# A change to a kernel

A Trainium2 kernel in raw Bass. Each change is traced through the code before it is run; then its result is given, and at the end why.

## The inputs

From the reference program:

~~~python
D_MODEL = 1024
BATCH = 1
SEQ = 512
DEPTH = 1
HEAD_DIM = 64
A_GROUPS = ((128, 1), (512, 4), (2048, 16))
A_HEADS = 4
B_Q_HEADS = 8
B_KV_HEADS = 2
B_GROUP = B_Q_HEADS // B_KV_HEADS
B_WINDOW = 128
C_HEADS = 4
X_HEADS = 4
MEM_LEN = 256
D_FF = -(-8 * D_MODEL // (3 * 256)) * 256
NUM_BUCKETS = 32
MAX_DISTANCE = 2048
BLOCK = 128
N_A_BIAS = len(A_GROUPS) * A_HEADS
N_BIAS_HEADS = N_A_BIAS + B_Q_HEADS
FGATE_BIAS = 3.0
NEG_INF = -1e30
LN_EPS = 1e-5
ALPHA = (2 * DEPTH) ** 0.25
BETA = (8 * DEPTH) ** -0.25
IN_SPLITS = (
    len(A_GROUPS) * A_HEADS * HEAD_DIM,
    len(A_GROUPS) * A_HEADS * HEAD_DIM,
    len(A_GROUPS) * A_HEADS * HEAD_DIM,
    B_Q_HEADS * HEAD_DIM,
    B_KV_HEADS * HEAD_DIM,
    B_KV_HEADS * HEAD_DIM,
    C_HEADS * HEAD_DIM,
    C_HEADS * HEAD_DIM,
    C_HEADS * HEAD_DIM,
    C_HEADS,
    3 * D_MODEL,
)
IN_WIDTH = sum(IN_SPLITS)
SPLIT_POINTS = [int(p) for p in np.cumsum(IN_SPLITS)[:-1]]
~~~

The reference program's inputs, by name, type and shape:

~~~text
x: float32 [1, 512, 1024]
mem: float32 [1, 256, 1024]
w_in: float32 [1, 1024, 6916]
b_in: float32 [1, 6916]
attn_sinks: float32 [1, 8]
w_branch_a: float32 [1, 256, 1024]
w_branch_b: float32 [1, 512, 1024]
w_branch_c: float32 [1, 256, 1024]
w_mix_out: float32 [1, 1024, 1024]
ln1_g: float32 [1, 1024]
ln1_b: float32 [1, 1024]
w_xq: float32 [1, 1024, 256]
w_xkv: float32 [1, 1024, 512]
w_xo: float32 [1, 256, 1024]
ln2_g: float32 [1, 1024]
ln2_b: float32 [1, 1024]
w_ffn_in: float32 [1, 1024, 5632]
w_ffn_out: float32 [1, 2816, 1024]
ln3_g: float32 [1, 1024]
ln3_b: float32 [1, 1024]
rel_bias: float32 [32, 20]
~~~

## The kernel

This version passes the check below. Parts that the changes do not touch are left out, as marked.

~~~python
from contextlib import ExitStack
import numpy as np
import concourse.bass as bass
from concourse import mybir
from concourse.alu_op_type import AluOpType as ALU
F32 = mybir.dt.float32
F32R = mybir.dt.float32r
BF16 = mybir.dt.bfloat16
ACT = mybir.ActivationFunctionType
P = 128
D = 1024
SEQ = 512
# ... lines 13 to 16 left out
N_AH, N_G = 4, 3
# ... lines 18 to 69 left out
PG = 31
PM = PG + 8
# ... lines 72 to 81 left out
FRONT = ([("piece", 18), ("scores", 0), ("piece", 19), ("scores", 1), ("piece", 20), ("scores", 2), ("piece", 21),
          ("scores", 3), ("piece", 22), ("piece", 23), ("piece", 24), ("forward", 0), ("piece", 25), ("piece", 26),
# ... lines 84 to 123 left out
    order += [("P1", -1), ("P4", -2), ("P3", -2), ("P6", -1), ("P5", -1), ("P7", -1), ("P2", -1), ("P4", -1), ("P3", -1)]
    for i in range(1, N_PAIR):
        for n in range(3 * i - 3, 3 * i):
            inner = n > 3 * i - 3
            order.append(("P1", n))
            if inner:
                order.append(("P4", n - 1))
            order.append(("P5", n))
            if inner:
                order.append(("P3", n - 1))
            order += [("P6", n), ("P2", n), ("P7", n)]
        n = 3 * i - 1
        order += [("K0", 2 * i), ("K4", 2 * i), ("P4", n), ("P3", n), ("K0", 2 * i + 1), ("K4", 2 * i + 1)]
    return order
GATE_OP = {key: m for m, key in enumerate(gate_products_in_order())}
N_GATE_OPS = len(GATE_OP)
N_GATE_BLOCK = 3 * (N_PAIR - 1)
GATE_HALVES = (N_HEAD_BLOCK // 2 + (N_GATE_BLOCK + 1) // 2, N_HEAD_BLOCK // 2 + N_GATE_BLOCK // 2)
def out_op(kind, k):
    return N_DEEP * OUT_PRODUCTS.index(kind) + k
def counted(p):
    if p >= PO + T_FIRST:
        return p - 2 * N_BLOCK - (T_FIRST - N_FIRST)
    return p if p < PO else p - 2 * N_BLOCK
def band_at(t):
    return 0 if t == 0 else P + (t - 1) * 256
# ... lines 150 to 156 stand in the diff
    return [([own[0], prev[1], own[1], prev[2]], [(0, 0, 256, 0), (1, 256, 256, 128)]),
            ([own[2], prev[3], own[3]], [(2, 0, 256, 256), (3, 256, 128, 384)])]
def head_units(h):
    base = 2048 * h
    return ([("A0", h, 0, 0, 128, base), ("A0", h, 1, 128, 256, base + 128)],
            [("A0", h, 2, 0, 256, base + 384), ("A0", h, 3, 256, 256, base + 640)],
            [("A1", h, s, s * P, P, base + 896 + s * P) for s in range(TT)],
            [("A2", h, s, s * P, P, base + 1408 + s * P) for s in range(TT)])
def make_jobs():
    jobs = []
    for h in range(N_AH):
        base, pair, part = 2048 * h, h - h % 2, h % 2
        even, odd = head_units(pair), head_units(pair + 1)
        banks = [even[2 * part], odd[2 * part], even[2 * part + 1], odd[2 * part + 1]]
        g0 = band_groups(base)
        groups = [(g0[0][0], g0[0][1], "A0", h, True, False), (g0[1][0], g0[1][1], "A0", h, False, True)]
        for at, kind, b0, first in ((1, "A1", 896, True), (3, "A2", 1408, False)):
            groups.insert(at, ([base + b0 + s * P for s in range(TT)], [(s, s * P, P, s * P) for s in range(TT)],
                               kind, h, first, not first))
        jobs.append((banks, groups, sum(head_units(h), [])))
    for pair in range(N_BH // 2):
        banks, groups = [[], [], [], []], []
        for i in range(2):
            h, base = 2 * pair + i, 2048 * pair + 1024 * i
            banks[i] = [("B", h, 0, 0, 128, base), ("B", h, 1, 128, 256, base + 128)]
            banks[2 + i] = [("B", h, 2, 0, 256, base + 384), ("B", h, 3, 256, 256, base + 640)]
# ... lines 183 to 212 left out
    order, split = [], PVBC
# ... lines 214 to 220 left out
def side_work(jobs):
    side = [[] for _ in range(N_GROUP_PAIRS)]
    for j in range(4, N_SELF):
        first = 2 * j - 7 if j < 8 else C_SCORES_AT[j - 8]
# ... lines 225 to 227 left out
def build_layer(nc, A, out):
    JOBS = make_jobs() + make_cross_jobs()
    SIDE = side_work(JOBS)
    N_JOB = len(JOBS)
    units_before, groups_before = [0], [0]
    for banks, groups, _ in JOBS:
        units_before.append(units_before[-1] + sum(map(len, banks)))
        groups_before.append(groups_before[-1] + len(groups))
    bank_list = [(j, b) for j, (banks, _, _) in enumerate(JOBS) for b in range(len(banks))]
# ... lines 237 to 243 left out
    for j, (_, groups, _) in enumerate(JOBS):
        if groups[0][2] == "C":
            if j % 2 == 0:
                group_list += [(jj, g) for g in range(len(groups)) for jj in (j, j + 1)]
        else:
            group_list += [(j, g) for g in range(len(groups))]
    assert groups_before[N_SELF] == 2 * N_GROUP_PAIRS
# ... lines 251 to 265 left out
    N_OUT = FIRST_X // 2
    out_begin = [min(n for n in acc_of if acc_of[n] == 2 * k) // 2 for k in range(N_OUT)]
    out_end = [max(acc_end[2 * k], acc_end[2 * k + 1]) // 2 for k in range(N_OUT)]
# ... lines 269 to 283 left out
    with ExitStack() as ctx:
# ... lines 285 to 364 left out
            prob = sb("prob", [P, 4, 2048], F32, st)
# ... lines 366 to 473 left out
        proj_out = sem("proj_out")
        score_ps = sem("score_ps")
        neg_ready, exp_done, rsum_ready = sem("neg_ready"), sem("exp_done"), sem("rsum_ready")
        prob_dve, prob_pool = sem("prob_dve"), sem("prob_pool")
        esink_done = sem("esink_done")
        pt_ps, pt_act, pt_dve, av_done = sem("pt_ps"), sem("pt_act"), sem("pt_dve"), sem("av_done")
# ... lines 480 to 513 left out
        branch_in = sem("branch_in")
        gx_whole, gx_sum, gx_hi, gx_lo = sem("gx_whole"), sem("gx_sum"), sem("gx_hi"), sem("gx_lo")
        g_t1_done, g_t2_done, g_t3_done, g_t4_done = sem("g_t1_done"), sem("g_t2_done"), sem("g_t3_done"), sem("g_t4_done")
        g_hi, g_lo, g_prod = sem("g_hi"), sem("g_lo"), sem("g_prod")
        g_seed, g_u2, g_u3, g_c22, g_c12 = sem("g_seed"), sem("g_u2"), sem("g_u3"), sem("g_c22"), sem("g_c12")
        sig_left, sig_second = sem("sig_left"), sem("sig_second")
        stored = sem("stored")
        def stat_col(kind, h, t):
            if kind == "X":
                return 48 + h * TT + t
            return {"B": 0, "C": 32}[kind] + h * TT + t
        POOL_SCALES = (1, 3)
        def prob_at(kind, at, cols):
            return (probx if kind == "X" else prob)[:, at // 2048, at % 2048:at % 2048 + cols]
        def scale_units(j):
            for kind, h, t, _, cols, at in JOBS[j][2]:
                if kind == "A0":
                    f = factor[:, t, 0, h:h + 1]
                else:
                    f = factor_s[:, 0 if kind == "A1" else 1, t, h:h + 1]
                yield prob_at(kind, at, cols), f
        def scaled_before(j):
            return sum(len(JOBS[k][2]) for k in range(j + 1) if (k in POOL_SCALES) == (j in POOL_SCALES))
        def scaled_for(j, g):
            after = len(JOBS[j][2]) - (3, 8, 8, 12)[g]
            return scaled_before(j) - after
# ... lines 540 to 546 stand in the diff
            i = n - groups_before[N_SELF]
            return (4, 5, 0, 1, 6, 7, 4, 5)[i] if i >= 0 else 4 + n % 2
        X_RECIP = (2, 7)
        def turned_probs(n):
            i = n - groups_before[N_SELF]
            if i >= PT_SLOTS:
                return probx[:, 0, 512 * (i - PT_SLOTS):512 * (i - PT_SLOTS) + 512]
            return (ptx if i >= 0 else pt)[:, n % PT_SLOTS, :]
        def acc_half(kind, h):
            i = (h + (kind in ("A1", "A2"))) % 2
            return slice(64 * i, 64 * i + 64)
        def pt_count(n):
            first_x = groups_before[N_SELF]
            if n >= first_x + PT_SLOTS:
                return pt_act, first_x // 2 + n - first_x - PT_SLOTS + 1
            if n >= first_x:
                return pt_dve, first_x // 2 + n - first_x + 1
            return (pt_act, pt_dve)[n % 2], n // 2 + 1
        def split_slot(p):
            for first, n, hi, lo in ((PM + 2, 4, x_hi, x_lo), (PKX, 2, k_hi, k_lo), (PXQ, 2, c_hi, c_lo), (PXO + 1, 1, k_hi, k_lo)):
                if first <= p < first + n:
                    return hi[:, p - first, :], lo[:, p - first, :]
            if p == PXO:
                return c_hi[:, 2, :], c_lo[:, 2, :]
            if PF + 2 <= p < PF + 4:
                return c_hi[:, PF + 3 - p, :], c_lo[:, PF + 3 - p, :]
# ... lines 573 to 587 left out
        def x_sum(j, part):
            if j == 4:
                return (xt_hi, xt_lo)[part][:, 0:4, 256:512]
            return quarter(((s1_hi, s1_lo), (s2_hi, s2_lo), (s3_hi, s3_lo))[j - 1][part])
        def left_operand(kind, part):
            x = (xt_hi, xt_lo)[part]
# ... lines 594 to 599 left out
            return x_sum({"P5": 1, "P6": 2, "P7": 3, "P3": 4}[kind], part)
# ... lines 601 to 616 left out
        def op_slot(m, part):
            w = (w_hi, w_lo)[part][(m + 2) % 4 // 2]
# ... lines 619 to 638 left out
        def head_sum(j, part):
            if part:
                return HEAD_LOW[j - 1]
            return quarter(a4_hi) if j == 4 else quarter(a_hi[:, j - 1, :])
        def gate_sum(j, part):
            if j == 4:
                return (xt_hi, xt_lo)[part][:, 0:4, HI]
            return quarter(((gs1_hi, gs1_lo), (s2_hi, s2_lo), (gs3_hi, gs3_lo))[j - 1][part])
        def gate_left(kind, n, part):
            x = (xt_hi, xt_lo)[part]
# ... lines 649 to 654 left out
            return (head_sum if n < 0 else gate_sum)({"P5": 1, "P6": 2, "P7": 3, "P3": 4}[kind], part)
        def raw_of(n):
            return n % 2 if n >= 0 else (n + 1) % 2
        def gate_slot(n, m, part):
            at = m + 2 if n < 0 else m
            w = (w_hi, w_lo)[part][at % 4 // 2]
# ... lines 661 to 697 left out
        def h_left(kind, part):
            h = (h_hi, h_lo)[part]
# ... lines 700 to 710 left out
            return {"P5": (g1_hi, g1_lo), "P7": (g3_hi, g3_lo)}[kind][part][:, :, :]
# ... lines 712 to 718 left out
        def out_slot(m, part):
            return (w_hi, w_lo)[part][1 - m % 4 // 2][:, 512 * (m % 2):512 * (m % 2) + 512]
# ... lines 721 to 817 left out
        def _(sp):
# ... lines 819 to 879 left out
            for q in range(4):
                sp.wait_ge(lo_done, PG + 2 * q - 2)
# ... lines 882 to 893 left out
            for i in range(1, N_PAIR):
                for n in range(3 * i - 3, 3 * i):
                    if n == 0:
                        sp.wait_ge(lo_done, PG + 6)
                    elif n == 1:
                        sp.wait_ge(lo_done, PG + 8)
# ... lines 900 to 974 left out
        def _(pool):
# ... lines 976 to 1027 left out
            def scale_probs(j):
                for v, f in scale_units(j):
                    pool.tensor_scalar(v, v, f, None, ALU.mult).then_inc(prob_pool, 1)
            pool.wait_ge(factor_ready, 2)
            for j in POOL_SCALES:
                scale_probs(j)
            def widen(k):
                kind, h, _ = acc_kind[2 * k]
# ... lines 1036 to 1084 left out
        def _(act):
            def split(p):
                c = chunk_of(p)
                act.wait_ge(raw_in[c % 2], arrive_at[c])
                if p == PO:
                    act.wait_ge(prod_done, PRODUCT["P5", LAST] + 1)
                elif PO < p < PO + 3:
                    act.wait_ge(prod_done, PRODUCT["P7", LAST] + 1 if p == PO + 1 else len(PRODUCT))
                elif p == PO + T_FIRST:
                    act.wait_ge(out_prod, out_op("P6", N_DEEP))
                elif p == PO + T_FIRST + 1:
                    act.wait_ge(right_lo, out_op("P5", N_DEEP))
                elif p == PO + T_FIRST + 2:
                    act.wait_ge(piece_done, counted(PO + N_FIRST - 1) + 1)
                elif p == PO + T_FIRST + 3:
                    act.wait_ge(right_lo, out_op("P1", N_DEEP))
                elif p > PO + T_FIRST + 3:
                    act.wait_ge(out_prod, out_op("P4", 2 * (p - PO - T_FIRST - 3)))
                elif PVBC <= p < PVBC + 2:
                    act.wait_ge(g_prod, GATE_OP["P2" if p == PVBC else "P3", -1] + 1)
                elif p >= 2:
                    act.wait_ge(piece_done, counted(slot_spent(p)) if p < PO else counted(slot_spent(p) + 2) - 2)
                src, hi, _ = raw_piece(p)
                act.copy(hi, src).then_inc(hi_done, pieces_counted(p))
# ... lines 1109 to 1120 left out
            def exps(j, b):
                units = JOBS[j][0][b]
                first = bank_units_end[(j, b)] - len(units)
                for u, (kind, h, t, _, cols, at) in enumerate(units):
                    if kind[0] == "A":
                        g = int(kind[1])
                        nm, dn = stat_a[:, t, g, 0, h:h + 1], stat_a[:, t, g, 1, h:h + 1]
                    else:
                        c = stat_col(kind, h, t)
                        nm, dn = nmax[:, c:c + 1], psum_[:, c:c + 1]
                    act.wait_ge(neg_ready, first + u + 1)
                    v = prob_at(kind, at, cols)
                    act.activation(v, v, ACT.Exp, bias=nm, scale=-1.0, accum_out=dn).then_inc(exp_done, 1)
                if kind == "B" and b >= 2:
                    act.activation(esink[:, h * TT:(h + 1) * TT], nmax[:, h * TT:(h + 1) * TT], ACT.Exp,
                                   bias=sink[:, h:h + 1]).then_inc(esink_done, 1)
            def pt_drain(n):
                if pt_count(n)[0] is pt_act:
                    j, g = group_list[n]
                    act.wait_ge(pt_ps, n + 1)
                    if PT_SLOTS <= n < groups_before[N_SELF] + PT_SLOTS:
                        act.wait_ge(av_done, n - PT_SLOTS + 1)
                    w = P * len(JOBS[j][1][g][0])
                    act.copy(turned_probs(n)[:, 0:w], ps[:, turn_bank(n), 0:w]).then_inc(pt_act, 1)
            def first_part(k):
                act.wait_ge(av_done, acc_end[2 * k] + 1)
                half_ = acc_half("A0", k)
                act.copy(qk[half_, k // 2, :], ps[half_, acc_bank(2 * k), :]).then_inc(acc_act, 1)
            def recip_copy(k):
                act.wait_ge(recip_ps, k - N_AH + 1)
                act.wait_ge(acc_dve, k - 1)
                act.copy(qk[:, T_RECIP + k % 2, :], ps[:, recip_bank(k), :]).then_inc(recip_out, 1)
# ... lines 1153 to 1172 left out
            def gate_round(kind, n):
# ... lines 1174 to 1187 left out
                else:
                    act.wait_ge(piece_done, PG + 7 if first < 2 else PG + 8)
# ... lines 1190 to 1197 left out
            def gate_u2(n):
                act.wait_ge(g_prod, GATE_OP["P6", n] + 1)
                if 2 - N_HEAD_BLOCK <= n < 0:
                    act.wait_ge(proj_out, PQA + 2 * (block_no(n) - 1))
# ... lines 1202 to 1263 left out
            act.copy(one_hot_b[:, 0:SEG_N], one_hot[:, :]).then_inc(one_hot_ready, 1)
            split(PV0)
            for j in (1, 2, 3, 4):
                act.wait_ge(gx_sum, 4)
                act.copy(head_sum(j, 0), HEAD_SUMS[j - 1]).then_inc(gx_hi, 1)
            split(PV0 + 1)
            head_blocks()
            for what, n in front_for_splitters():
                if what == "split":
                    if n != AMID_SCORES:
                        split(n)
                elif what == "scores":
                    for b in range(len(JOBS[n][0])):
                        exps(n, b)
                        if (n, b) == (N_AH - 1, 1):
                            split(AMID_SCORES)
                elif what == "piece":
                    if n == 22:
                        act.wait_ge(abs_ready, 1)
                        act.activation(fl[:, 1, :, :], fl[:, 0, :, :], ACT.Exp).then_inc(act_f, 1)
                        act.wait_ge(act_f, 1)
                        act.activation(fl[:, 2, :, :], fl[:, 1, :, :], ACT.Ln, bias=1.0).then_inc(act_f, 1)
                elif what == "turns":
                    pt_drain(n)
                elif what == "forward":
                    act.wait_ge(diff_ready, 1)
# ... lines 1290 to 1306 stand in the diff
                out_hi(m)
            act.wait_ge(o_ab_lo, N_OUT_AB)
            act.wait_ge(o_lo_done, KT - N_OUT_AB)
            def sigmoid(dst, src, i, br, b):
                col = 30 + 8 * br + 2 * i + b
                return act.activation(dst, src, ACT.Sigmoid, bias=bias_t[:, col:col + 1])
            def plain_sigmoid(q):
                act.wait_ge(piece_done, PG + q + 1)
                sigmoid(sg[:, q, :], ps[:, q, :], 0, q // 2, q % 2).then_inc(sig_done, 1)
            def gate_sum_round(j, at):
                act.wait_ge(gx_sum, 4 + at)
                if j == 4:
                    act.wait_ge(piece_done, PG + 6)
                act.copy(gate_sum(j, 0), (GS1, GS2, GS3, GS4)[j - 1]).then_inc(gx_hi, 1)
            def sigmoid_left(n):
                i, br = n // 3 + 1, n % 3
                act.wait_ge(g_prod, GATE_OP["P2", n] + 1)
                act.wait_ge(merged_even, i)
                sigmoid(sg[:, 2 * br, LO], gate_a(n), i, br, 0).then_inc(sig_left, 1)
            def sigmoid_right(n):
                i, br = n // 3 + 1, n % 3
                act.wait_ge(g_prod, GATE_OP["P4", n] + 1)
                sigmoid(sg[:, 2 * br, HI], gate_c(n), i, br, 0).then_inc(sig_left, 1)
            def sigmoid_second(n):
                i, br = n // 3 + 1, n % 3
                act.wait_ge(g_c22, block_no(n) + 1)
# ... lines 1333 to 1387 left out
            for q in range(7):
                if q:
                    split(PG + q + 1)
# ... lines 1391 to 1441 left out
            for b in range(4):
                exps(N_SELF, b)
            for b in range(4):
                exps(N_SELF + 1, b)
            split(PF)
            for g in range(PT_SLOTS):
                pt_drain(gx + PT_SLOTS + g)
# ... lines 1449 to 1636 left out
        def _(dve):
# ... lines 1638 to 1644 left out
            def rest_of(p):
                dve.wait_ge(hi_done, counted(p) + 1)
                src, hi, lo = raw_piece(p)
                dve.tensor_tensor(lo, src, f32(hi), ALU.subtract).then_inc(lo_done, pieces_counted(p))
# ... lines 1649 to 1670 left out
            def drain_piece(p):
                if p == PV0 + 1:
                    dve.wait_ge(piece_done, p + 1)
                    for b in range(2):
                        dve.tensor_tensor(va[:, 2 * b:2 * b + 2, 0:256], ps[:, b, :].rearrange("p (t c) -> p t c", t=2),
                                          bv[:, 0:256].unsqueeze(1).broadcast_to([P, 2, 256]), ALU.add).then_inc(proj_out, 1)
                elif p == PV12 + 3:
                    dve.wait_ge(piece_done, p + 1)
                    for t in range(TT):
                        dve.tensor_tensor(va[:, t, 256:768], ps[:, 2 + t, :], bv[:, 256:768], ALU.add).then_inc(proj_out, 1)
                elif p == PVBC + 3:
                    dve.wait_ge(piece_done, p + 1)
                    for t in (3, 0, 1, 2):
                        dve.tensor_tensor(vbc[:, t, :], ps[:, 4 + t, 0:VBC_N], bv[:, 768:768 + VBC_N], ALU.add).then_inc(proj_out, 1)
                    dve.wait_ge(proj_out, 18 + 4)
                    dve.scalar_tensor_tensor(out=fl[:, 0, :, :], in0=vbc[:, :, 384:388], scalar=-1.0,
                                             in1=vbc[:, :, 384:388], op0=ALU.mult, op1=ALU.min).then_inc(abs_ready, 1)
                elif PQB <= p < PG:
# ... lines 1689 to 1691 left out
                    if n == 4:
# ... lines 1693 to 1697 left out
                        ins.then_inc(proj_out, 1)
                    elif n < 7:
                        tile, col = (T_QB + n, 18 + n) if n < 4 else (T_QC + n - 5, 24 + n - 5)
                        dve.tensor_scalar(qk[:, tile, :], ps[:, bank, :], bias_t[:, col:col + 1], SCALE,
                                          ALU.add, ALU.mult).then_inc(proj_out, 1)
                    else:
                        dve.tensor_scalar(qk[:, T_KC + n - 7, :], ps[:, bank, :], bias_t[:, 26 + n - 7:27 + n - 7], None,
                                          ALU.add).then_inc(proj_out, 1)
            def scores_out(j, banks=None):
                for b in banks or range(len(JOBS[j][0])):
                    units = JOBS[j][0][b]
                    dve.wait_ge(score_ps, bank_index[(j, b)] + 1)
                    bank = score_bank(j, b)
                    for kind, h, t, c0, cols, at in units:
                        dst = prob_at(kind, at, cols)
                        start = HUGE
                        if kind == "A0":
                            bias, nm = tab1[:, h, 256 - cols:256], stat_a[:, t, 0, 0, h:h + 1]
                        elif kind == "A1":
                            bias, nm = tab4[:, h, :], stat_a[:, t, 1, 0, h:h + 1]
                        elif kind == "A2":
                            bias, nm = tab16[:, h, :], stat_a[:, t, 2, 0, h:h + 1]
                        else:
                            c = stat_col(kind, h, t)
                            nm = nmax[:, c:c + 1]
                            if kind == "B":
                                bias, start = tab1[:, N_AH + h, 256 - cols:256], neg_sink[:, h:h + 1]
                            elif kind == "C":
                                bias = causal[:, SEQ - cols:]
                            else:
                                bias = zero[:, 0:cols]
                        dve.tensor_tensor_reduce(dst, ps[:, bank, c0:c0 + cols], bias, -1.0, start, ALU.add, ALU.min,
                                                 nm).then_inc(neg_ready, 1)
# ... lines 1731 to 1740 left out
            def scale_probs(j, part=slice(0, None)):
                for v, f in list(scale_units(j))[part]:
                    dve.tensor_scalar(v, v, f, None, ALU.mult).then_inc(prob_dve, 1)
            def pt_drain(n):
                if pt_count(n)[0] is pt_dve:
                    j, g = group_list[n]
                    dve.wait_ge(pt_ps, n + 1)
                    if n >= PT_SLOTS:
                        dve.wait_ge(av_done, n - PT_SLOTS + 1)
                    w = P * len(JOBS[j][1][g][0])
                    dve.tensor_copy(turned_probs(n)[:, 0:w], ps[:, turn_bank(n), 0:w]).then_inc(pt_dve, 1)
# ... lines 1752 to 1763 left out
            def out_drain(k):
                kind, h, _ = acc_kind[2 * k]
                bank = acc_bank(2 * k)
                dve.wait_ge(av_done, acc_end[2 * k + 1] + 1)
                if kind == "A0":
                    dve.wait_ge(acc_act, k + 1)
                    half_ = slice(64 * (h % 2), 64 * (h % 2) + 64)
                    o = qk[half_, h // 2, :].rearrange("p (i s) -> p i s", s=4)
                    dve.tensor_tensor(o, ps[acc_half("A1", h), bank, :].rearrange("p (s i) -> p i s", s=4), o,
                                      ALU.add).then_inc(acc_dve, 1)
                else:
                    dve.wait_ge(recip_out, k - N_AH + 1)
                    tile = {"B": T_QB, "C": T_QC}[kind] + h // 2
                    dve.tensor_tensor(qk[:, tile, :], ps[:, bank, :], qk[:, T_RECIP + k % 2, :], ALU.mult).then_inc(acc_dve, 1)
# ... lines 1778 to 1782 left out
            rest_of(2)
            x_rest(6)
            x_rest(7)
            rest_of(3)
# ... lines 1787 to 1808 left out
            def head_second(n):
# ... lines 1810 to 1817 left out
                if p < T_KA:
                    dve.tensor_scalar(dst, src, bias_t[:, p:p + 1], SCALE, ALU.add, ALU.mult).then_inc(proj_out, 2)
                else:
                    dve.tensor_scalar(dst, src, bias_t[:, p:p + 1], None, ALU.add).then_inc(proj_out, 2)
            def head_blocks():
# ... lines 1823 to 1863 left out
                rest_of(PVBC)
# ... lines 1865 to 1882 left out
            rest_of(PV0)
# ... lines 1884 to 1887 left out
            rest_of(PV0 + 1)
# ... lines 1889 to 1894 left out
            for what, n in front_for_splitters():
                if what == "split":
                    rest_of(n)
                elif what == "scores":
                    scores_out(n)
                elif what == "turns":
                    pt_drain(n + 1)
                elif what == "piece":
                    drain_piece(n)
                    if n == 28:
                        dve.wait_ge(factor_ready, 2)
                        scale_probs(0)
# ... lines 1907 to 1936 left out
                    link(dve.tensor_tensor(comb_min[:, :, :], nm[0], nm[1], ALU.min))
                    link(dve.tensor_tensor(comb_min[:, :, :], comb_min[:, :, :], nm[2], ALU.min))
                    dve.tensor_tensor(comb_e[:, :, :, :], comb_min[:, :, :].unsqueeze(2).broadcast_to([P, TT, N_G, N_AH]),
                                      stat_nat[:, :, :, 0, :], ALU.subtract).then_inc(diff_ready, 1)
                    dve.wait_ge(comb_exp, 1)
                    link(dve.tensor_tensor(comb_z[:, :, :, :], comb_e[:, :, :, :], stat_nat[:, :, :, 1, :], ALU.mult))
                    link(dve.tensor_tensor(comb_min[:, :, :], comb_z[:, :, 0, :], comb_z[:, :, 1, :], ALU.add))
                    link(dve.tensor_tensor(comb_min[:, :, :], comb_min[:, :, :], comb_z[:, :, 2, :], ALU.add))
                    link(dve.reciprocal(comb_min[:, :, :], comb_min[:, :, :]))
                    link(dve.tensor_tensor(factor[:, :, :, :], comb_e[:, :, :, :],
                                           comb_min[:, :, :].unsqueeze(2).broadcast_to([P, TT, N_G, N_AH]), ALU.mult))
                    dve.wait_ge(moved_ps, 1)
                    split3(parts[:, :, 0:48], factor[:, :, :, :].rearrange("p t g h -> p (t g h)"),
                           rest[:, 0:48]).then_inc(fparts_ready, 1)
                elif what == "back":
                    dve.wait_ge(cumt_ps, 1)
                    dve.wait_ge(const_ready, 6)
                    for at in (0, 64):
                        dve.tensor_copy(gates_t[at:at + 3 * N_CH, :], ps[at:at + 3 * N_CH, 3, :]).then_inc(cumt_out, 1)
                    dve.wait_ge(back_ps, 1)
                    link(dve.tensor_copy(moved[:, 0:96], ps[:, 2, 0:96]))
                    msw = moved[:, 0:96].rearrange("p (g s c h) -> p g s c h", g=2, s=TT, c=3)
                    for g in range(2):
                        link(dve.tensor_tensor(factor_s[:, g, :, :], msw[:, g, :, 0, :], msw[:, g, :, 1, :], ALU.add))
                        dve.tensor_tensor(factor_s[:, g, :, :], factor_s[:, g, :, :], msw[:, g, :, 2, :], ALU.add).then_inc(factor_ready, 1)
            def out_lo(m):
# ... lines 1963 to 1982 stand in the diff
            def merge_times(i, b, br):
                f = 2 * i + b
                if br == 0:
                    if i == 0:
                        dve.wait_ge(piece_done, PG + 7 + b)
                        dve.wait_ge(sig_done, 6)
                    else:
                        dve.wait_ge(g_prod, GATE_OP["K4", f] + 1)
                    if f:
                        dve.wait_ge(merge_step, 6 * f)
                if i:
                    n = 3 * i - 3 + br
                    if b == 0:
                        dve.wait_ge(sig_left, 2 * block_no(n) + 2)
                    else:
                        dve.wait_ge(sig_second, n + 1)
                done = merge_step if br < 2 else merged_even if b == 0 else merged_odd
                dve.tensor_tensor(mt[:, br, :], ps[:, branch_banks(i, b)[br], :], sg[:, 2 * br + b, :], ALU.mult).then_inc(done, 1)
            def merge_add(i, b, br):
                dve.wait_ge(merge_step, 6 * (2 * i + b) + br + 1)
                if br == 2:
                    dve.wait_ge(merged_even if b == 0 else merged_odd, i + 1)
                dve.tensor_tensor(mt[:, 0, :], mt[:, 0, :], mt[:, br, :], ALU.add).then_inc(merge_step, 1)
            def merge_rest(f):
                dve.wait_ge(merge_step, 6 * f + 5)
                dve.tensor_tensor(m_lo[:, f, :], mt[:, 0, :], f32(m_hi[:, f, :]), ALU.subtract).then_inc(merge_step, 1)
# ... lines 2009 to 2045 left out
            def gate_tail(i):
# ... lines 2047 to 2062 left out
                if last:
                    rest_of(PM)
# ... lines 2065 to 2068 left out
            rest_of(PG + 2)
# ... lines 2070 to 2072 left out
            rest_of(PG + 3)
# ... lines 2074 to 2079 left out
            rest_of(PG + 4)
# ... lines 2081 to 2085 left out
            rest_of(PG + 5)
            gate_sum_rest(2, 3)
            rest_of(PG + 6)
            rest_of(PG + 7)
# ... lines 2090 to 2107 left out
            rest_of(PM + 1)
# ... lines 2109 to 2167 left out
            for p in range(PM + 2, PKX + 2):
                rest_of(p)
# ... lines 2170 to 2197 left out
            rest_of(PXQ)
            rest_of(PXQ + 1)
            turn_tile(1, 3)
            rest_of(PVX)
# ... lines 2202 to 2204 left out
            rest_of(PVX + 1)
            query_out(0, 1)
            rest_of(PXO)
            query_out(1, 0)
            rest_of(PXO + 1)
            dve.wait_ge(zero_ready, 1)
            scores_out(N_SELF)
            query_out(1, 1)
            scores_out(N_SELF + 1, [0, 1])
            cross_sums(0)
            scores_out(N_SELF + 1, [2, 3])
            dve.wait_ge(piece_done, PVX + 2)
            dve.tensor_copy(vx[:, :, :], ps[:, 2, :].rearrange("p (m c) -> p m c", m=2)).then_inc(memkv_out, 1)
            pt_drain(gx)
            pt_drain(gx + 1)
            cross_sums(1)
            pt_drain(gx + 2)
            pt_drain(gx + 3)
            rest_of(PF)
# ... lines 2224 to 2227 left out
            rest_of(PF + 1)
# ... lines 2229 to 2240 left out
            rest_of(PF + 2)
# ... lines 2242 to 2245 left out
            rest_of(PF + 3)
# ... lines 2247 to 2319 left out
            def ffn_block(n):
# ... lines 2321 to 2337 left out
                if n == LAST:
                    rest_of(PO)
# ... lines 2340 to 2377 left out
            rest_of(PO + 1)
# ... lines 2379 to 2410 left out
            rest_of(PO + 2)
# ... lines 2412 to 2416 left out
            rest_of(PO + 3)
# ... lines 2418 to 2425 left out
            rest_of(PO + 4)
            h_rest("P6")
            h_rest("P3")
            rest_of(PO + 5)
# ... lines 2430 to 2435 left out
            rest_of(PO + 6)
# ... lines 2437 to 2442 left out
            rest_of(PO + 7)
# ... lines 2444 to 2475 left out
            for k in range(N_DEEP):
                out_rest("P7", k)
                if k < 2:
                    rest_of(PO + T_FIRST + k)
            out_rest("P3", 0)
            rest_of(PO + T_FIRST + 2)
# ... lines 2482 to 2486 left out
            rest_of(PO + T_FIRST + 3)
# ... lines 2488 to 2490 left out
            rest_of(PO + FF_T - 2)
            rest_of(PO + FF_T - 1)
# ... lines 2493 to 2502 left out
        def _(pe):
# ... lines 2504 to 2537 left out
            def keep_warm(n):
                for _ in range(n):
# ... lines 2540 to 2568 left out
            def gate_product(kind, n):
# ... lines 2570 to 2575 left out
                if kind == "P1":
                    if n == -N_HEAD_BLOCK:
                        pe.wait_ge(proj_out, 4)
                        pe.wait_ge(seg_ready, 2)
                    elif n == 1 - N_HEAD_BLOCK:
                        pe.wait_ge(proj_out, PQA)
# ... lines 2582 to 2647 left out
            def scores(j, banks=None):
                banks = list(banks or range(len(JOBS[j][0])))
                for some in [banks[i:i + 2] for i in range(0, len(banks), 2)]:
                    for b in some:
                        prev = [(jj, bb) for jj, bb in bank_list if jj < j and score_bank(jj, bb) == score_bank(j, b)]
                        if prev:
                            pe.wait_ge(neg_ready, bank_units_end[prev[-1]])
                    n_units = len(JOBS[j][0][some[0]])
                    for u in range(n_units):
                        for b in some:
                            kind, h, t, c0, cols, at = JOBS[j][0][b][u]
                            q, k = operands(kind, h, t)
                            ins = pe.matmul(ps[:, score_bank(j, b), c0:c0 + cols], q, k, start=True, stop=kind != "C")
                            if u == n_units - 1 and kind != "C":
                                ins.then_inc(score_ps, 1)
                        for b in some:
                            kind, h, t, c0, cols, at = JOBS[j][0][b][u]
                            if kind == "C":
                                one, gates = key_gates(h, cols)
                                ins = pe.matmul(ps[:, score_bank(j, b), c0:c0 + cols], one, gates, start=False, stop=True)
                                if u == n_units - 1:
                                    ins.then_inc(score_ps, 1)
# ... lines 2670 to 2680 left out
            def turn_probs(n):
                j, g = group_list[n]
                offs = JOBS[j][1][g][0]
                if j >= N_SELF:
                    pe.wait_ge(exp_done, units_before[j] + 4 * (g // 2 + 1))
                elif j >= N_AH:
                    pe.wait_ge(exp_done, exps_of(j))
                else:
                    pe.wait_ge(prob_pool if j in POOL_SCALES else prob_dve, scaled_for(j, g))
                if n >= 2 and j < N_SELF:
                    pe.wait_ge(*pt_count(n - 2))
                kind = JOBS[j][1][g][2]
                for c, at in enumerate(offs):
                    ins = pe.transpose(ps[:, turn_bank(n), c * P:(c + 1) * P], prob_at(kind, at, P), ident[:, :])
                ins.then_inc(pt_ps, 1)
            def turn_recip(k):
                pe.wait_ge(recip_wide, k - N_AH + 1)
                pe.wait_ge(acc_dve, k)
                for t in range(TT):
                    cols = slice(t * P, (t + 1) * P)
                    ins = pe.transpose(ps[:, recip_bank(k), cols], qk[:, T_WIDE + k % 2, cols], ident[:, :])
                ins.then_inc(recip_ps, 1)
# ... lines 2703 to 2707 left out
            def times_v(n):
                work = []
                for i in (n, n + 1):
                    j, g = group_list[i]
                    _, products, kind, h, first, last = JOBS[j][1][g]
                    m = acc_of[i]
                    pe.wait_ge(*pt_count(i))
                    if first and 4 <= m < FIRST_X:
                        pe.wait_ge(acc_dve, m // 2 - 1)
                        if m // 2 > N_AH:
                            pe.wait_ge(recip_out, m // 2 - N_AH)
                    work.append([(ps[acc_half(kind, h), acc_bank(m), q0:q0 + cols], v_tile(kind, h, kb),
                                  turned_probs(i)[:, c0:c0 + cols], first and x == 0, last and x == len(products) - 1)
                                 for x, (kb, c0, cols, q0) in enumerate(products)])
                a, b = work
                for x in range(max(len(a), len(b))):
                    for one in (a, b):
                        y = x - max(len(a), len(b)) + len(one)
                        if y >= 0:
                            dst, lhs, rhs, start, stop = one[y]
                            ins = pe.matmul(dst, lhs, rhs, start=start, stop=stop, skip_group_check=True)
                            if y == len(one) - 1:
                                ins.then_inc(av_done, 1)
            for what, n in FRONT:
                if what == "scores":
                    if n == 0:
                        pe.wait_ge(proj_out, 18)
                    scores(n)
                elif what == "piece":
# ... lines 2737 to 2743 left out
                    else:
                        m = p - PQB
                        pe.wait_ge(proj_out, 18 + m + 1)
                        tile_piece(p, 4 + (m + 3) % 4)
                elif what == "turns":
                    pe.wait_ge(proj_out, 22 + 7)
                    turn_probs(n)
                    turn_probs(n + 1)
# ... lines 2752 to 2760 left out
                                            pv[:, :, s, 1:3, :].rearrange("p c g x -> p g c x"), start=(s == 0), stop=(s == TT - 1))
                    ins.then_inc(moved_ps, 1)
                    pe.wait_ge(lparts_ready, 1)
                    lv = lparts[:, :, :].rearrange("p c (t h) -> p c t h", t=TT)
                    for t in range(TT):
                        for s in range(t + 1):
                            m = upper[:, 0:P] if s == t else upper[:, P:2 * P]
                            ins = pe.matmul(ps[:, 1, 12 * t:12 * t + 12], m, lv[:, :, s, :], start=(s == 0), stop=(s == t))
                    ins.then_inc(cum_ps, 1)
                else:
                    pe.wait_ge(cum_ready, 1)
                    for at in (0, 64):
                        for t in range(TT):
                            ins = pe.matmul(ps[at:at + 3 * N_CH, 3, t * P:(t + 1) * P],
                                            cparts[:, t, :, :].rearrange("p h c -> p (h c)"), shift[:, 384:384 + P], start=True,
                                            stop=True)
                    ins.then_inc(cumt_ps, 1)
                    pe.wait_ge(fparts_ready, 1)
                    fv = parts[:, :, 0:48].rearrange("p c (t g h) -> p c t g h", t=TT, g=N_G)
                    back = ps[:, 2, 0:96].rearrange("p (g s c h) -> p g s c h", g=2, s=TT, c=3)
                    for s in range(TT):
                        for t in range(TT):
                            c = 384 + s - P * t
                            ins = pe.matmul(back[:, :, s, :, :], shift[:, c:c + 4 * (P - 1) + 1:4],
                                            fv[:, :, t, 1:3, :].rearrange("p c g h -> p g c h"), start=(t == 0), stop=(t == TT - 1))
                    ins.then_inc(back_ps, 1)
# ... lines 2787 to 2806 stand in the diff
                    p = PG + q
                    if first and q == 0:
                        pe.wait_ge(neg_ready, units_before[N_SELF])
                    if first and q == 4:
                        pe.wait_ge(pt_act, N_GROUP_PAIRS)
                        pe.wait_ge(pt_dve, N_GROUP_PAIRS)
                    pe.wait_ge(lo_done, i * 8 + (p + 1))
                    if q == 0 and not first:
                        pe.wait_ge(merged_even, i)
                    if q == 1 and not first:
                        pe.wait_ge(merged_odd, i)
                    tile_piece(p, q, ks=range(GATE_AHEAD if first and q == 0 else 0, KT))
                for b in range(2):
                    p = PG + 6 + b
                    pe.wait_ge(lo_done, i * 8 + (p + 1))
                    pe.wait_ge(o_ab_lo, N_OUT_AB)
                    pe.wait_ge(o_lo_done, KT - N_OUT_AB)
                    if first:
                        pe.wait_ge(acc_dve, N_OUT)
                    pe.wait_ge(sig_done, i * 6 + (1 if b == 0 else 4))
                    wh, wl = (w[p % 2][:, :].rearrange("p (k c) -> p k c", k=KT) for w in (w_hi, w_lo))
                    for bank, (k0, k1) in zip((6, 7, 0) if b == 0 else (1, 2, 3), ((0, 2), (2, 6), (6, 8))):
                        for k in range(k0, k1):
                            ins = mm3(ps[:, bank, :], wh[:, k, :], wl[:, k, :], o_hi[:, k, :], o_lo[:, k, :], k == k0, k == k1 - 1)
                    ins.then_inc(piece_done, 1)
# ... lines 2832 to 2874 left out
            def rows_tail(p0, n_k, n_tail, t, a_hi, a_lo, ready=None, halves=(0, 1), part=slice(0, None)):
                ks = range(n_k - n_tail, n_k)[part]
# ... lines 2877 to 2926 left out
            rows_tail(PM, KT, N_TAIL, 3, m_hi, m_lo, halves=(1,), part=slice(0, 2))
            turn_tile(1, 2)
            rows_tail(PM, KT, N_TAIL, 3, m_hi, m_lo, halves=(1,), part=slice(2, None))
# ... lines 2930 to 2943 left out
            def memory_values(n, part=range(4)):
                pe.wait_ge(lo_done, PVX + n + 1)
                ins = v_piece_two(pe, PVX + n, w_hi, w_lo, memt_hi, memt_lo, ps, 4 * n, range(2), lambda t: (2, 256 * t), mm3,
                                  natural, part)
                if part[-1] == 3:
# ... lines 2949 to 2960 left out
            scores(N_SELF)
# ... lines 2962 to 2964 left out
            scores(N_SELF + 1)
            memory_values(0, range(2, 4))
            memory_values(1)
            turn_probs(gx)
            turn_probs(gx + 1)
            pe.wait_ge(neg_ready, bank_units_end[(N_SELF + 1, 1)])
            turn_probs(gx + 2)
            turn_probs(gx + 3)
# ... lines 2973 to 2975 left out
            turn_probs(gx + 4)
            turn_probs(gx + 5)
            pe.wait_ge(*pt_count(gx + 1))
            turn_probs(gx + 6)
            turn_probs(gx + 7)
            times_v(gx)
            times_v(gx + 2)
            pe.wait_ge(*pt_count(gx + 5))
            turn_cross_recip(1)
            times_v(gx + 4)
            times_v(gx + 6)
            pe.wait_ge(oxl_done, 1)
            for t in range(2):
                rows_tail(PXO, 2, 2, t, ox_hi, ox_lo, part=slice(0, 1))
            pe.wait_ge(oxl_done, 3)
            for t in range(2):
                rows_tail(PXO, 2, 2, t, ox_hi, ox_lo, part=slice(1, 2))
            pe.wait_ge(oxl_done, 4)
            rows_tail(PXO, 2, 2, 2, ox_hi, ox_lo)
            rows_tail(PXO, 2, 2, 3, ox_hi, ox_lo, halves=(0,), part=slice(0, 1))
            turn_tile_halves(0)
            rows_tail(PXO, 2, 2, 3, ox_hi, ox_lo, halves=(0,), part=slice(1, 2))
# ... lines 2998 to 3145 left out
def v_piece_two(pe, p, w_hi, w_lo, x_hi, x_lo, ps, k0, tiles, place, mm3, pick, part=range(4)):
    wh, wl = (w[p % 2][:, :].rearrange("p (k c) -> p k c", k=4) for w in (w_hi, w_lo))
    for kk in part:
# ... lines 3149 to 3176 left out
~~~

## The check

Each version is built for the chip and then run in the instruction-level simulator with its race detector on. The run must end, and the outputs must be finite and agree with the reference within bounds. A version can fail by a data race, a semaphore race, a deadlock, NaN or inf, wrong values, a read of memory that it has not written, or a refusal by the build. The simulator fills memory that was never written with NaN and refuses most reads of bytes that still belong to an earlier tile.

## Change 1, to the kernel above

~~~diff
--- before.py
+++ after.py
@@ -150,7 +150,8 @@
 N_SELF = 12
 N_GROUP_PAIRS = 22
 C_AT = [0, 128, 384, 768]
-C_SCORES_AT = [10, 12, 14, 16]
+C_SCORES_AT = [11, 13, 15, 17]
+PAIRED = range(1, 17, 2)
 def band_groups(base):
     own = [base + band_at(t) + (P if t else 0) for t in range(TT)]
     prev = [None] + [base + band_at(t) for t in range(1, TT)]
@@ -540,7 +541,7 @@
         def exps_of(j):
             return units_before[(j | 1) + 1 if JOBS[j][1][0][2] == "C" else j + 1]
         RECIP_AT = [n + 1 for n in out_begin[N_AH:]]
-        SUMS_AT = {j: 2 * j - 4 if j < 8 else C_SCORES_AT[j - 7] + 1 for j in [4, 5, 6, 7, 8, 10]}
+        SUMS_AT = {j: 2 * j - 4 if j < 8 else C_SCORES_AT[j - 7] + (2 if j == 8 else 1) for j in [4, 5, 6, 7, 8, 10]}
         def score_bank(j, b):
             return (0, 1, 6, 7)[b] if j >= N_SELF else b
         def turn_bank(n):
@@ -1290,17 +1291,37 @@
                     act.activation(comb_e[:, :, :, :], comb_e[:, :, :, :], ACT.Exp).then_inc(comb_exp, 1)
             def out_hi(m):
                 act.copy(o_hi[:, m, :], qk[:, OUT_TILES[m], :]).then_inc(o_hi_done, 1)
-            for i in range(N_GROUP_PAIRS):
+            def out_first(i):
+                if i in out_end[:N_AH]:
+                    first_part(out_end.index(i))
+            def out_recip(i):
+                if i in RECIP_AT:
+                    recip_copy(N_AH + RECIP_AT.index(i))
+            def side_exps(i):
+                for j, b in SIDE[i]:
+                    exps(j, b)
+            pt_drain(2)
+            split(PG + 1)
+            for i in PAIRED:
+                if i > 1:
+                    pt_drain(2 * i)
+                out_first(i - 1)
+                side_exps(i - 1)
+                pt_drain(2 * i + 2)
+                out_first(i)
+                out_recip(i)
+                out_recip(i + 1)
+                side_exps(i)
+            first_alone = PAIRED[-1] + 2
+            pt_drain(2 * first_alone)
+            for i in range(first_alone, N_GROUP_PAIRS):
                 if i + 1 < N_GROUP_PAIRS:
                     pt_drain(2 * i + 2)
-                if i - 1 in out_end[:N_AH]:
-                    first_part(out_end.index(i - 1))
-                if i == 0:
-                    split(PG + 1)
-                if i in RECIP_AT:
-                    recip_copy(N_AH + RECIP_AT.index(i))
-                for j, b in SIDE[i - 1] if i else []:
-                    exps(j, b)
+                out_first(i - 1)
+                out_recip(i)
+                side_exps(i - 1)
+                if i == first_alone:
+                    side_exps(i)
             act.wait_ge(av_done, groups_before[N_SELF])
             act.wait_ge(acc_dve, N_OUT)
             for m in range(N_OUT_AB, KT):
@@ -1963,20 +1984,41 @@
                 dve.wait_ge(o_hi_done, m - N_OUT_AB + 1)
                 dve.tensor_tensor(o_lo[:, m, :], qk[:, OUT_TILES[m], :], f32(o_hi[:, m, :]), ALU.subtract).then_inc(o_lo_done, 1)
             dve.wait_ge(table_in, 16 * N_TAB_ALL)
-            for i in range(N_GROUP_PAIRS):
-                if i + 1 < N_GROUP_PAIRS:
-                    pt_drain(2 * i + 3)
-                if i == 0:
-                    rest_of(PG + 1)
-                if i < 2:
-                    scale_probs(2, slice(6 * i, 6 * i + 6))
+            def side_sums(i):
                 for j in range(N_AH, N_SELF):
                     if SUMS_AT.get(j) == i:
                         sums_out(j)
-                if i - 1 in out_end:
-                    out_drain(out_end.index(i - 1))
-                for jj, b in SIDE[i]:
-                    scores_out(jj, [b])
+            def drain_ended(i):
+                if i in out_end:
+                    out_drain(out_end.index(i))
+            def side_scores(i, part):
+                for j, b in SIDE[i][part]:
+                    scores_out(j, [b])
+            both = slice(0, 2)
+            pt_drain(3)
+            rest_of(PG + 1)
+            scale_probs(2, slice(0, 6))
+            for i in PAIRED:
+                if i > 1:
+                    pt_drain(2 * i + 1)
+                else:
+                    scale_probs(2, slice(6, 12))
+                side_sums(i)
+                drain_ended(i - 1)
+                side_scores(i, both)
+                side_scores(i + 1, slice(0, 1))
+                pt_drain(2 * i + 3)
+                side_scores(i + 1, slice(1, 2))
+                side_sums(i + 1)
+                drain_ended(i)
+            first_alone = PAIRED[-1] + 2
+            pt_drain(2 * first_alone + 1)
+            for i in range(first_alone, N_GROUP_PAIRS):
+                if i + 1 < N_GROUP_PAIRS:
+                    pt_drain(2 * i + 3)
+                side_sums(i)
+                drain_ended(i - 1)
+                side_scores(i, both)
             out_drain(N_OUT - 1)
             for m in range(N_OUT_AB, KT):
                 out_lo(m)
@@ -2787,20 +2829,40 @@
             pe.wait_ge(factor_ready, 2)
             pe.wait_ge(cumt_out, 2)
             pe.wait_ge(const_ready, 6)
-            for i in range(N_GROUP_PAIRS):
+            def side_scores(i):
+                if SIDE[i]:
+                    scores(SIDE[i][0][0], [b for _, b in SIDE[i]])
+            def out_recip(i):
+                if i in RECIP_AT:
+                    turn_recip(N_AH + RECIP_AT.index(i))
+            def turn_both(i):
+                turn_probs(2 * i)
+                turn_probs(2 * i + 1)
+            turn_both(1)
+            pe.wait_ge(proj_out, 22 + 9)
+            times_v(0)
+            first_alone = PAIRED[-1] + 2
+            for i in PAIRED:
+                if i > 1:
+                    turn_both(i)
+                side_scores(i)
+                side_scores(i + 1)
+                turn_both(i + 1)
+                out_recip(i)
+                out_recip(i + 1)
+                times_v(2 * i)
+                if i + 2 == first_alone:
+                    turn_both(first_alone)
+                times_v(2 * i + 2)
+            for i in range(first_alone, N_GROUP_PAIRS):
                 if 2 * i + 2 == group_index[(N_SELF - 2, 0)]:
                     pe.wait_ge(lo_done, PG + 1)
                     pe.wait_ge(neg_ready, bank_units_end[(N_SELF - 1, 0)])
                     tile_piece(PG, 0, signal=False, ks=range(GATE_AHEAD))
                 if i + 1 < N_GROUP_PAIRS:
-                    turn_probs(2 * i + 2)
-                    turn_probs(2 * i + 3)
-                if SIDE[i]:
-                    scores(SIDE[i][0][0], [b for _, b in SIDE[i]])
-                if i in RECIP_AT:
-                    turn_recip(N_AH + RECIP_AT.index(i))
-                if i == 0:
-                    pe.wait_ge(proj_out, 22 + 9)
+                    turn_both(i + 1)
+                side_scores(i)
+                out_recip(i)
                 times_v(2 * i)
             def gate_iteration(i, first=False):
                 for q in range(6):
~~~

### Trace

**Step 1. Inventory in diff order.**
- Constants: `C_SCORES_AT` becomes 11, 13, 15, 17. `PAIRED` = 1, 3, ..., 15. This moves the C scores in `SIDE`.
- `SUMS_AT`: job 8 goes from 13 to 15, job 10 from 17 to 18. Jobs 4 to 7 keep 4, 6, 8, 10.
- ACT loop: two pairs per trip for i = 1..15, then 17..21 singly. It touches pt slots, `prob`, the `dn` columns, `pt_act`, `exp_done`, `acc_act` and `recip_out`.
- DVE loop: the same split. It touches `prob`, `neg_ready`, `pt_dve`, `prob_dve`, `acc_dve` and the sums.
- PE loop: the same split. Scores go to banks 0..3 and turns to banks 4, 5. It touches `score_ps`, `pt_ps`, `recip_ps` and `av_done`.

**Step 2. Group numbers.** Jobs 0..3 have 4 groups each (pairs 0..7). There are 22 pairs, and the B jobs 4..7 take pairs 8..15. The C jobs are interleaved two at a time: (8, g),(9, g) in pairs 16..18 and (10, g),(11, g) in pairs 19..21. So group 38 is (10,0) and 39 is (11,0). The test `2 * i + 2 == group_index[(N_SELF - 2, 0)]` is met at i = 18, inside the single loop. That placement holds.

**Step 3. Turning and draining, first trips.** PE: turns 2, 3; `times_v(0)`; trip 1: scores, turns 4, 5, `times_v(2)`, `times_v(4)`. Turn 4 waits `pt_count(2)`, supplied by ACT's `pt_drain(2)`. Turn 5 waits DVE's `pt_drain(3)`. ACT's `pt_drain(4)` needs `av_done` >= 1 with four slots, and `times_v(0)` precedes. In trip 3, `pt_drain(6)` needs 3 and `pt_drain(8)` needs 5; trip 1 issued products for pairs 1 and 2, giving 6. No cycle here.

**Step 4. Middle and end of the paired part.** In trip i, `pt_drain(2i+2)` needs `av_done` 2i-1, and pair i-1 was multiplied at the end of the previous trip. At i = 15, `turn_both(17)` stands before `times_v(32)`. Turn 34 waits the drain of 32, which ACT's `pt_drain(2 * i + 2)` at i = 15 gives. ACT then does `pt_drain(34)`, needing `av_done` 31, and `times_v(30)` gives 32. Every drain from 2 to 42 occurs once on ACT and from 3 to 43 once on DVE.

**Step 5. Could new scores overwrite probabilities not yet turned?** Job 4 writes `prob` slot 0 from SIDE 1, and job 0 owns pairs 0 and 1. PE issues `turn_both(1)` before those score matmuls, and by the Trainium skill's TensorE page matmuls complete in program order. DVE writes only after `score_ps`. For job 5 in trip 3, `turn_both(3)` comes first in the same way. These are ordered.

**Step 6. Reciprocals.** Taking job 4's output as k = 4 over pairs 8, 9, its reciprocal is at index 9. `turn_recip(4)` needs `acc_dve` 4, and DVE's `drain_ended(7)` at the end of trip 7 gives it. ACT's `out_recip(9)` gives `recip_out` 1 before DVE's `drain_ended(9)`. `times_v(20)` needs `acc_dve` 4 and `recip_out` 1, both available. Sums for jobs 4..7 fall at 4, 6, 8, 10, each in the second half of an odd trip. The body of `sums_out` is left out, so its waits are not counted.

**Step 7. Which indices does SIDE fill for job 11?** The filling lines are left out, but `first` is 17 for j = 11. Nothing suggests that it is other than the first index used. Is there a deadlock, if banks of job 11 also lay in `SIDE[18]`? At i = 18 PE does `turn_both(19)` before `side_scores(18)`, and turn 38 waits for all exponentials through job 11. That would hang. The passing version, however, put job 10's sums at 17, ahead of DVE's SIDE 17 scores. That agrees with job 11 filling only its first index. The printed lines do not establish the hang.

**Step 8. ACT's coverage of SIDE.** Paired trips call `side_exps(i - 1)` and `side_exps(i)`: 0, 1, 2, 3, ..., 14, 15. The single loop then runs:
- i = 17: `side_exps(i - 1)` handles 16, and `if i == first_alone: side_exps(i)` handles 17.
- i = 18: `side_exps(i - 1)` handles 17 again.
- i = 19..21: 18, 19, 20.

Index 17 is handled twice. Its scores are made once: PE's `side_scores(17)` and DVE's `side_scores(i, both)` each run once.

**Step 9. Does a wait or guard neutralise the repeat?** `exps` waits `neg_ready` >= first+u+1, already met and monotone. It then executes `act.activation(v, v, ACT.Exp, bias=nm, scale=-1.0, accum_out=dn)` in place. So job 11's probabilities are exponentiated a second time, the denominators are written again, and `exp_done` gets extra increments. No guard closes this.

**Step 10. Who reads those bytes meanwhile?** PE's turn of group 38 waits `exp_done` >= `units_before[12]`, which the first set of exponentials meets. ACT at i = 18 first does `pt_drain(38)`, waiting `pt_ps` >= 39: turn 38 is complete, but not turn 39. After that ACT rewrites job 11's blocks. Turn 39 and later 41, 43 read C probabilities with waits on `exp_done` values already reached and on drains of earlier groups. For turn 39 that drain is DVE's `pt_drain(37)`; nothing names the second activation. In the other direction ACT has no wait for turn 39 or later ones before its second write. ScalarE and TensorE are independent queues, so the in-place write and the transpose read are unordered. DVE's sums for job 10 at index 18 are likewise exposed on `dn`.

**Step 11. Further consequences.** The surplus on `exp_done` lets the cross-attention turns, which wait `units_before[j] + 4 * (g // 2 + 1)`, pass early against `probx`. Wrong values also follow for whichever blocks are read after the repeat. Both come later than the conflict at trip 18.

**Step 12. Weighing.** The paired schedule itself traces cleanly through slots, turns and reciprocals. The repeated `side_exps(17)` leaves an ACT write to `prob` unordered with PE transposes of job 11, and a race detector should meet it before outputs are compared. The remaining risk to this forecast is a hang from the unseen filling of `SIDE[18]`. The forecast is a data race.

Verdict before the run: it fails with a data race (chance of passing: 4 in 100).

### Result

The version failed with a data race.

~~~text
RaceCondition: Single-core race (core 0)
WRITE(prob) without proper synchronization with prior op READ(prob) which is PE instruction #1435, but this WRITE is only synchronized with PE instructions through #1431.
Prior Instruction I-6572 :  PE Matmult out=[dt.float32@ps_set+2944:[[4096, 128], [1, 128]]] in=[dt.float32@ident_set:[[128, 128], [1, 128]], dt.float32@prob_set+6912:[[8192, 128], [1, 128]]] start_tensor_calc=True stop_tensor_calc=True is_transpose=True tile_size=(128, 128) tile_position=(0, 0)  update:S[pt_ps]++1
Current Instruction I-1165 : ACT Activation wait:S[neg_ready]>=96 out=[dt.float32@prob_set+6912:[[8192, 128], [1, 512]], dt.float32@psum__set+47:[[64, 128], [1, 1]]] in=[dt.float32@prob_set+6912:[[8192, 128], [1, 512]], dt.float32@nmax_set+47:[[64, 128], [1, 1]], -1, 0] func=ActivationFunctionType.Exp  update:S[exp_done]++1
~~~

## Trying a fix

Steps 8 to 10 found this. I-1165 is the repeated `side_exps(17)` on `psum__set+47`, job 11's last unit. #1431 likely ends turn 38, and #1435 (I-6572) is turn 39's fourth transpose. The early call must stay, since turn 38 needs it; only the trip 18 repeat must go.

~~~diff
--- before.py
+++ after.py
@@ -1320,7 +1320,7 @@
                 out_first(i - 1)
                 out_recip(i)
-                side_exps(i - 1)
                 if i == first_alone:
-                    side_exps(i)
+                    side_exps(i - 1)
+                side_exps(i)
             act.wait_ge(av_done, groups_before[N_SELF])
             act.wait_ge(acc_dve, N_OUT)
~~~

ACT now handles indices 16 and 17 at trip 17 and each later index once in its own trip, so job 11 is exponentiated once and `exp_done` carries no surplus. `pt_drain(38)` still follows the exponentials on which turn 38 depends. A filled `SIDE[18]` would hang, but PE already issued turn 39 in the failing run. The remaining risk is a fault in the later trips, for example around the sums of job 10 or the last reciprocals, whose bodies are partly left out. Chance of passing: 88 in 100.

The patched version passed the check.

The run confirms that each index handled once clears the race, and that the later trips bring no second fault in the simulator; the patched version was not run on a chip. The patch cures the fault. It adds no wait and keeps the paired schedule. Dropping the repeat alone, with `side_exps(i - 1)` moved under the test, would serve only if indices 18 to 21 are empty.

## Why change 1 failed

The deciding rule comes from the code: a wait for turn 38 does not cover turn 39, so ACT may not rewrite in place what turn 39 reads. Before change 1 the loop called `SIDE[i - 1]` once per trip, and no index came twice.

A chip would be harmed. The Trainium skill's overview page makes unsynchronised access by independent engines a real hazard. The code also applies exp twice to values that later turns read, and rewrites their denominators.

The trace in hindsight. The forecast was right. Steps 8 to 10 decided it: index 17 handled twice, and ACT protected only through turn 38.

Step 7 rested on left-out lines for how `SIDE` is filled. The pass settles it: turn 38 waits for all exponentials through job 11, and PE issues turns 38 and 39 before `side_scores(18)`. Had `SIDE[18]` held a bank of job 11, the patched version would hang, so it holds none. Step 6 left the body of `sums_out` uncounted; the pass closes that for the simulator.

Step 11's early cross-attention turns and wrong values were not reached in the failing version. The patched version lacks the repeat and so the `exp_done` surplus.

To carry over. When a loop is split into paired and single parts, list for each engine every index its in-place helper is called with, across the seam, and check that each index occurs exactly once. A catch-up call for one index must not be repeated by the next trip's `i - 1` call.
